# A change to a kernel

A Trainium2 kernel in raw Bass. Each change is traced through the code before it is run; then its result is given, and at the end why.

## The inputs

From the reference program:

~~~python
D_MODEL = 1024
BATCH = 1
SEQ = 256
DEPTH = 1
CHUNK = 64
Q_BLOCK = 128
HEAD_DIM = 64
H_DIFF = 4
H_FOX = 6
H_CHUNK = 6
N_PREV_CHUNKS = 8
REL_CLIP = 128
D_FF = 2816
CONV_WIDTH = 3
PLE_DIM = 256
EPS = 1e-6
NEG_INF = -1e30
W_DIFF = H_DIFF * HEAD_DIM
W_FOX = H_FOX * HEAD_DIM
W_CHUNK = H_CHUNK * HEAD_DIM
MIX_WIDTH = W_DIFF + W_FOX + W_CHUNK
IN_SIZES = (W_DIFF,) * 5 + (W_FOX,) * 3 + (H_FOX,) + (W_CHUNK,) * 3
IN_COLS = sum(IN_SIZES)
IN_SPLITS = tuple(int(c) for c in np.cumsum(IN_SIZES)[:-1])
ALIBI_SLOPES = tuple(2.0 ** (-8.0 * (h + 1) / H_DIFF) for h in range(H_DIFF))
DEPTH_2 = 2
MEM_LEN = 256
N_EVEN = (DEPTH_2 + 1) // 2
N_ODD = DEPTH_2 // 2
MLSTM_HEADS = 4
MLSTM_DQK = 64
MLSTM_DV = 128
MLSTM_CHUNK = 64
GATE_SOFTCAP = 15.0
SB_HEADS = 4
SB_DH = 128
SB_BLOCK = 128
GDN_HEADS = 8
GDN_DK = 128
GDN_DV = 128
GDN_CONV = 4
GDN_CHUNK = 64
XA_HEADS = 4
XA_DH = D_MODEL // XA_HEADS
D_FF_2 = 4 * D_MODEL
ML_QK = MLSTM_HEADS * MLSTM_DQK
AB_OUT = ML_V + SB_W
def setup_inputs(seed=0):
    out = dict(first_inputs(seed))
    for name, value in second_inputs(seed + 1).items():
        if name != "x":
            out[name + "_2"] = value
    return out
def setup_inputs(seed=0):
    import zlib
    import numpy as np
    out = dict(_drawn_inputs(seed))
    spreads = {}
    factors = {'rel_bias': 5.333,
     'conv_b': 3.318,
     'ln_ple': 5.499,
     'mix_norm_2': 3.103,
     'ab_b_i_2': 8.0,
     'ab_head_gain_2': 8.0,
     'c_head_gain_2': 8.0,
     'xa_norm_2': 8.0,
     'mem_norm_2': 8.0,
     'mlp_norm_2': 2.761,
     'final_norm_2': 2.856}
    for name, (base, spread) in spreads.items():
        noise = np.random.default_rng([zlib.crc32(name.encode()), seed]).standard_normal(out[name].shape)
        drawn = base * np.exp(spread * noise) if base else spread * noise
        out[name] = jnp.asarray(drawn.astype(out[name].dtype))
    for name, factor in factors.items():
        out[name] = (out[name] * factor).astype(out[name].dtype)
    return out
~~~

## The kernel

This version passes the check below. Parts that the changes do not touch are left out, as marked.

~~~python
from contextlib import ExitStack
import concourse.bass as bass
from concourse import mybir
P = 128
T = 256
TT = T // P
D = 1024
DC = D // P
EPS = 1e-6
BIG = 1e30
RING = 4
UNIT = 2048
# ... lines 13 to 28 left out
def weight_plan():
# ... lines 30 to 36 left out
    def keys(l, *pieces):
        for i in pieces:
            c0, tiles = KEY_PIECES[l][i]
            plan.append((f"xk{l}_{i}", f"xa_wk{l}", "cols" if tiles == 2 else "half", c0 * P))
    def values(j):
        rows("v", "w_in", DC, 2560 + 256 * j, 256)
# ... lines 43 to 81 left out
def build_two_blocks(nc, I, out):
    plan = weight_plan()
    first_unit = {}
    first_part, unit_of = [], []
# ... lines 86 to 90 left out
    with ExitStack() as ctx:
        def sb(name, shape, dtype=F32):
            return ctx.enter_context(nc.sbuf_tensor(name, shape, dtype))
# ... lines 94 to 127 left out
        PS = ctx.enter_context(nc.psum_tensor("ps", [P, 8, 512], F32))
        G, A = 0, 4
# ... lines 130 to 143 left out
        HT = pair(0, DC)
# ... lines 145 to 153 left out
        s_lo = sem("weights_lo_ready")
        s_used = sem("part_used")
# ... lines 156 to 166 left out
        S = {}
        def named(name):
            if name not in S:
                S[name] = sem(name)
            return S[name]
# ... lines 172 to 176 left out
        def dve_then(ins):
            chain_n["dve"] += 1
            ins.then_inc(s_dve_chain, 1)
            nc.vector.wait_ge(s_dve_chain, chain_n["dve"])
        def pool_then(ins):
            chain_n["pool"] += 1
            ins.then_inc(s_pool_chain, 1)
            nc.gpsimd.wait_ge(s_pool_chain, chain_n["pool"])
        dve, act, pool, pe = nc.vector, nc.scalar, nc.gpsimd, nc.tensor
        def weights_sp(sp, start, end):
            for n, (stage, w, kind, at) in enumerate(plan[start:end], start):
                slot = n % RING
                if n >= RING:
                    sp.wait_ge(s_lo, first_part[n - RING + 1])
# ... lines 191 to 202 left out
        def part_views(p):
            n = unit_of[p]
            f = p - first_part[n]
            r, h, l = raw[:, n % RING, :], WH[:, p % PARTS, :], WL[:, p % PARTS, :]
            if plan[n][2] == "rows":
                return r[:, f * PART:(f + 1) * PART], h, l
            if plan[n][2] == "half":
                r = r[:, 0:PART].rearrange("p (c n) -> p c n", c=DC)
            else:
                r = r.rearrange("p (c n) -> p c n", c=DC)[:, :, f * P:(f + 1) * P]
            return r, h.rearrange("p (c n) -> p c n", c=DC), l.rearrange("p (c n) -> p c n", c=DC)
        split_n = {"act": 0, "dve": 0}
        def split(eng, upto):
            who = "act" if eng is act else "dve"
            for p in range(split_n[who], min(upto + 1, len(unit_of))):
                r, h, l = part_views(p)
                n = unit_of[p]
                if eng is act:
                    act.wait_ge(s_unit[n % RING], 16 * (n // RING + 1))
                    if p >= PARTS:
                        act.wait_ge(s_used, p - PARTS + 1)
                    act.activation(h, r, ACT.Copy).then_inc(s_hi, 1)
                else:
                    dve.wait_ge(s_hi, p + 1)
                    dve.tensor_tensor(l, r, h.bitcast(F32), ALU.subtract).then_inc(s_lo, 1)
                split_n[who] = p + 1
# ... lines 229 to 232 left out
        def cols_part(n, f, rhs, bank, ready=None):
            p = first_part[n] + f
            pe.wait_ge(s_lo, p + 1)
            _r, wh, wl = part_views(p)
# ... lines 237 to 243 left out
            mm.then_inc(s_used, 1)
        def cols_unit(stage, u, rhs, bank, free=None, ready=None):
# ... lines 246 to 250 left out
        def cols_done(eng, stage, u, more=3):
# ... lines 252 to 254 left out
            eng.wait_ge(s_used, last + 1)
# ... lines 256 to 263 left out
        def rows_done(eng, stage, b, more=2):
# ... lines 265 to 268 left out
            else:
                eng.wait_ge(s_used, last_part(stage) + 1)
        def rows_product(stage, lhs, chunks, width=D, base=G, ready=None, free=None, free_tile=None, banks=None):
# ... lines 272 to 276 left out
            for k0 in range(0, chunks - 2 * per, per):
                pe.wait_ge(s_lo, p + 1)
                _r, wh, wl = part_views(p)
# ... lines 280 to 292 left out
                mm.then_inc(s_used, 1)
                p += 1
            pe.wait_ge(s_lo, p + 2)
# ... lines 296 to 301 left out
            for t in range(TT):
                for b in range(nb):
                    for k in last:
                        _r, wh, wl = part_views(p + (k - last[0]) // per)
# ... lines 306 to 309 left out
                        if t == TT - 1 and b == nb - 1 and (k - last[0]) % per == per - 1:
                            mm.then_inc(s_used, 1)
# ... lines 312 to 315 left out
        def first_half_dve(i, t):
            dve.wait_ge(s_stat, 4 * i + 2 * t + 1)
            dve.tensor_scalar(mean0[:, t:t + 1], stat[:, 2 * t:2 * t + 1], 1.0 / D, EPS, ALU.mult,
                              ALU.add).then_inc(s_mean0, 1)
        def norm_stats_act(i, src, ready, scaled=None):
# ... lines 321 to 344 left out
        def raw_turn_act(i, m, gain, ready, power, between=None, before=None):
# ... lines 346 to 364 left out
        def norm_dve(i, src, ready=None):
# ... lines 366 to 380 left out
        def turn_pe(m, src, ready, free=None):
# ... lines 382 to 404 left out
        def turn_dve(m, dst, gain=None, between=None):
            for c2 in range(4):
                dve.wait_ge(s_th, 4 * nth(m) + c2 + 1)
                if gain is None:
                    cc = slice(2 * c2, 2 * c2 + 2)
                    dve.tensor_tensor(dst[1][:, cc, :], PS[:, turn_bank(m) + c2, :].rearrange("p (c n) -> p c n", c=2),
                                      dst[0][:, cc, :].bitcast(F32), ALU.subtract).then_inc(s_tl, 1)
                else:
                    for c in (0, 1):
                        k = 2 * c2 + c
                        ins = dve.scalar_tensor_tensor(
# ... lines 416 to 440 left out
        def resid_add_dve(stage, i, scaled_by=None):
            for b in range(4):
                rows_done(dve, stage, b)
                x = X[:, b // 2, half(b % 2)]
                if scaled_by is None:
                    dve.tensor_tensor(x, PS[:, SUM_BANKS.get(stage, range(4))[b], :], x, ALU.add).then_inc(s_x, 1)
                else:
                    dve.wait_ge(s_rstd, 2 * scaled_by + 2)
                    dve.scalar_tensor_tensor(out=x, in0=PS[:, G + b, :], scalar=rstd[:, b // 2:b // 2 + 1], in1=x,
                                             op0=ALU.mult, op1=ALU.add).then_inc(s_x, 1)
# ... lines 451 to 489 left out
        PIN_t = sb("p_in", [P, TT, 256])
# ... lines 491 to 493 left out
        def consts_pool():
# ... lines 495 to 502 left out
            pool.sem_inc(s_const, 1)
# ... lines 504 to 520 left out
            pool.sem_inc(s_const, 1)
# ... lines 522 to 530 left out
            pool.sem_inc(named("tables"), 1)
# ... lines 532 to 558 left out
        PAIRS = []
# ... lines 560 to 592 left out
        def mix_pe():
# ... lines 594 to 603 left out
            def value_tile(q, t):
                p = first_part[q]
                pe.wait_ge(s_lo, p + 2)
                for k in range(DC):
                    _r, wh, wl = part_views(p + k // 4)
# ... lines 609 to 612 left out
                    if t and k % 4 == 3:
                        mm.then_inc(s_used, 1)
# ... lines 615 to 658 left out
            def weigh(b, s):
# ... lines 660 to 668 left out
                bank, v = pv_bank(b), P * PAIRS[b][4]
# ... lines 670 to 719 left out
        def mix_act():
            def square(q, u):
                act.wait_ge(s_used, first_part[q + 1])
# ... lines 723 to 730 left out
            def value(q, j):
                act.wait_ge(s_used, first_part[q + 1])
# ... lines 733 to 800 left out
        def mix_dve():
# ... lines 802 to 808 left out
            def fg_signs(s, q):
                dve.wait_ge(s_used, s + 1)
# ... lines 811 to 813 left out
                dve.scalar_tensor_tensor(out=FG[:, 2, :], in0=FG[:, 1, :], scalar=2.0, in1=FG[:, 0, :],
                                         op0=ALU.mult, op1=ALU.subtract).then_inc(named("fg_z"), 1)
# ... lines 816 to 828 left out
            def fg_rows():
# ... lines 830 to 833 left out
                dve.sem_inc(named("fg_ready"), 1)
            def low(b):
# ... lines 836 to 851 left out
            def scale_p(b):
# ... lines 853 to 856 left out
                if kind == "diff" and j:
                    dve_then(dve.tensor_scalar(r, r, lam[:, 5:6], None, ALU.mult))
                    for h in range(2):
                        for t, c0, nk in ((0, 0, P), (1, P, T)):
                            ins = dve.scalar_tensor_tensor(out=SN[:, 1, h, c0:c0 + nk], in0=SN[:, 1, h, c0:c0 + nk],
# ... lines 862 to 866 left out
                for t, c0, nk in ((0, 0, P), (1, P, T)):
                    p_t = SN[:, b % 2, :, c0:c0 + nk]
                    ins = dve.tensor_tensor(p_t, p_t, rt[:, :, t].unsqueeze(2).to_broadcast([P, 2, nk]), ALU.mult)
# ... lines 870 to 873 left out
            def out_low(b):
# ... lines 875 to 879 left out
                else:
                    dve.wait_ge(named("om_th"), weighed_before(b) - 1)
                    dve.tensor_tensor(om_t(1, c), o, om_t(0, c).bitcast(F32),
                                      ALU.subtract).then_inc(named("at_o"), 1)
# ... lines 884 to 887 left out
            def sub_low():
                dve.wait_ge(named("sub_th"), 1)
                dve.tensor_tensor(OMT[1], TD.rearrange("p (c n) -> p c n", c=2), OMT[0].bitcast(F32),
                                  ALU.subtract).then_inc(named("sub_tl"), 1)
# ... lines 892 to 943 left out
        def up_act():
# ... lines 945 to 949 left out
            def high(j):
# ... lines 951 to 968 left out
        def up_dve():
            def low(j):
                dve.wait_ge(named("up_gh"), j + 1)
                dve.tensor_tensor(GT[1][:, 2 * j:2 * j + 2, :], GF[:, j % 2, :, :],
                                  GT[0][:, 2 * j:2 * j + 2, :].bitcast(F32), ALU.subtract).then_inc(named("up_gl"), 1)
            for u in range(NUP):
# ... lines 975 to 978 left out
                for tap in (1, 0):
                    lag = 2 - tap
                    for f in range(2):
                        c = conv_cols[:, up_tile(u, f), :]
                        ins = dve.scalar_tensor_tensor(
# ... lines 984 to 1021 left out
        def ple_p_dve():
            dve.wait_ge(named("p_t"), 1)
            dve.tensor_tensor(PTT[1], PS[:, A + 3, :].rearrange("p (c n) -> p c n", c=2), PTT[0].bitcast(F32),
                              ALU.subtract).then_inc(named("p_l"), 1)
# ... lines 1026 to 1043 left out
        def ple_dve():
            for b in range(4):
# ... lines 1046 to 1050 left out
                dve.tensor_tensor(x, x, PG[:, b % 2, :], ALU.add).then_inc(s_x, 1)
# ... lines 1052 to 1192 left out
        def ab_act():
# ... lines 1194 to 1224 left out
            def high(c):
# ... lines 1226 to 1232 left out
            for s in range(NSL + DC - 1):
                split(act, base + s + 3)
                if s < 8 and s % 2:
                    u, tile = s // 2, SQK_TILE[s // 2]
                    act.wait_ge(s_used, base + s + 1)
# ... lines 1238 to 1255 left out
        def ab_dve():
# ... lines 1257 to 1261 left out
            dve.tensor_scalar(R(0), PS[0:4, A + 3, 0:T], gate_p[0:4, 1:2], None, ALU.add).then_inc(named("ab_row"), 1)
            dve_then(dve.tensor_scalar(R(6), PS[32:36, A + 3, 0:T], gate_p[32:36, 2:3], None, ALU.add))
            dve_then(dve.tensor_scalar(R(2), R(6), 0.0, None, ALU.min))
            dve.scalar_tensor_tensor(out=R(3), in0=R(2), scalar=2.0, in1=R(6), op0=ALU.mult,
                                     op1=ALU.subtract).then_inc(named("ab_row"), 1)
# ... lines 1267 to 1278 left out
            dve.sem_inc(named("ab_row"), 1)
            split_through(dve, "ab_g", 4)
            dve.wait_ge(named("ab_log"), 3)
            dve.sem_inc(named("ab_row"), 1)
# ... lines 1283 to 1288 left out
            dve.sem_inc(named("ab_row"), 1)
            def after_first(n):
# ... lines 1291 to 1296 left out
                if n < 4:
                    dve.scalar_tensor_tensor(out=u[:, 0:T], in0=z[:, 0:T], scalar=GC[:, 0, n:n + 1],
                                             in1=neg_ge[:, 0:2, :], op0=ALU.add, op1=ALU.add)
                    dve.scalar_tensor_tensor(out=u[:, T:384], in0=z[:, T:384], scalar=GC[:, 1, n:n + 1],
                                             in1=neg_ge[:, 2, :], op0=ALU.add, op1=ALU.add).then_inc(named("ab_u"), 1)
                else:
                    dve.tensor_tensor(u, z, neg_gt[:, :, :].rearrange("p a b -> p (a b)"),
                                      ALU.add).then_inc(named("ab_u"), 1)
            def after_l(n):
                if n < 4:
# ... lines 1307 to 1311 left out
                    dve.sem_inc(named("ab_w"), 1)
                    dve.sem_inc(named("ab_sec_read"), 1)
                else:
# ... lines 1315 to 1317 left out
                    dve.scalar_tensor_tensor(out=SP3[:, n % 2, :], in0=U3[:, n % 2, :], scalar=0.0,
                                             in1=L3[:, n % 2, :], op0=ALU.max, op1=ALU.add).then_inc(named("ab_sp"), 1)
            def after_second(n):
                dve.wait_ge(named("ab_second"), n + 1)
                dve.wait_ge(named("ab_sp"), n - 3)
                dve.scalar_tensor_tensor(out=U3[:, n % 2, :], in0=PS[:, 5, 0:384], scalar=-1.0,
                                         in1=U3[:, n % 2, :], op0=ALU.mult,
                                         op1=ALU.add).then_inc(named("ab_sec_read"), 1)
# ... lines 1326 to 1337 left out
            def low(c):
                dve.wait_ge(named("ab_th"), c // 2 + 1)
                dve.tensor_tensor(ab_group(1, c), PS[:, 7, :].rearrange("p (c n) -> p c n", c=2),
                                  ab_group(0, c).bitcast(F32), ALU.subtract).then_inc(named("ab_tl"), 1)
            def out_low(n):
                dve.wait_ge(named("ab_oh"), n - 3)
                dve.tensor_tensor(ab_t(1, n), PS[:, 6, 0:T], ab_t(0, n).bitcast(F32),
                                  ALU.subtract).then_inc(named("ab_o"), 1)
# ... lines 1346 to 1367 left out
        def head_squares_dve(o_all, sq, st, heads, told):
# ... lines 1369 to 1372 left out
            dve.sem_inc(named(told), 1)
# ... lines 1374 to 1379 left out
        def gate_gain_pool(gate, gain, heads, sem_name, per_tile, told):
            for t in range(TT):
                pool.wait_ge(named(sem_name), per_tile * (t + 1))
                g = gate[:, t, :].rearrange("p (h d) -> p h d", h=heads)
                pool.tensor_tensor(g, g, gain, ALU.mult).then_inc(named(told), 1)
# ... lines 1385 to 1391 left out
        def key_pe(l, i, bank, free=None):
# ... lines 1393 to 1426 left out
        def xa_pe(l, turn):
# ... lines 1428 to 1457 left out
            def weigh(h):
# ... lines 1459 to 1464 left out
                bank = (G, G + 1, A, A + 1)[h]
# ... lines 1466 to 1491 left out
            rows_product(f"xo{l}", chunk(XO), DC, ready=ready, free=lambda: pe.wait_ge(named("xa_o"), h0 + 2))
# ... lines 1493 to 1538 left out
        def xa_dve(l):
# ... lines 1540 to 1555 left out
            def out_low(h):
                dve.wait_ge(named("xa_oh"), h0 + h + 1)
                dve.tensor_tensor(XO[1][:, 2 * h:2 * h + 2, :],
                                  PS[:, XO_BANK[h], :].rearrange("p (c n) -> p c n", c=2),
                                  XO[0][:, 2 * h:2 * h + 2, :].bitcast(F32), ALU.subtract).then_inc(named("xa_o"), 1)
# ... lines 1561 to 1591 left out
        def mlp_act(l):
            for u in range(NM1):
# ... lines 1594 to 1599 left out
                act.sem_inc(named("m1_relu"), 1)
# ... lines 1601 to 1622 left out
        LT = view(48 * 256, (2, 2, 8, 64))
        ATC = view(56 * 256, (2, 8, P))
        ATT = view(64 * 256, (2, 8, P))
        YI = view(72 * 256, (2, 8, 64))
        XI = view(76 * 256, (2, 8, 64))
        XT = view(80 * 256, (2, 8, 64))
        XF = view(0, (2, 8, P))
# ... lines 1630 to 1639 left out
        GR = [HN[0:40, 0, T * j:T * (j + 1)] for j in range(4)]
        GS = [HN[0:8, 1, T * j:T * (j + 1)] for j in range(4)]
        CRK, CRQ = GS[1], GS[2]
        RBK = view(44 * 256, (2, T), 8, of=split_arena)
        RBQ = view(46 * 256, (2, T), 8, of=split_arena)
# ... lines 1645 to 1650 stand in the diff
        GCB = sb("gate_cols", [P, TT, 72])
        GE = sb("gate_col_exps", [P, TT, 40])
        GX = sb("chunk_end_exps", [P, 2, 8])
        DG = sb("g_last_diag", [8, 8])
        NEA = sb("a_exp", [40, 1])
        eps128_c = sb("eps128_c", [P, 1])
# ... lines 1657 to 1663 stand in the diff
            pool_then(pool.memset(SGN[32:40, :], 1.0))
            pool_then(pool.tensor_copy(IDP[0:64, :], ident[0:64, 0:64]))
            pool_then(pool.tensor_copy(IDP[64:128, :], ident[64:128, 64:128]))
            pool_then(pool.memset(HSEL[:, :, :], 0.0))
            for h in range(8):
                pool.memset(HSEL[:, h, h:h + 1], 1.0)
            pool_then(pool.memset(LM[:, :, :], 0.0))
            for i in range(LEVELS):
                b = 1 << i
                m = LM[:, i, :].rearrange("p (n h b) -> p n h b", h=2, b=b)[:, :, 1, :]
                n = P // (2 * b)
                pool_then(pool.memset(m, 1.0))
                pool_then(pool.affine_select(out=m, in_=m, compare_op=ALU.is_ge, fill=0.0, base=0,
# ... lines 1677 to 1682 stand in the diff
            return n % 4 // 2, n % 2 * 2
        def tok(c):
            return slice(c * P, (c + 1) * P)
        def c_pe():
            def free(u):
                if u == 3:
                    pe.wait_ge(named("c_row"), 1)
                if u >= 4:
                    pe.wait_ge(named("c_conv"), u - 3)
# ... lines 1692 to 1698 left out
            cols_unit("c_g", 0, HT, G + 3, lambda u: pe.wait_ge(s_x, 4 * 6), turned(9, pe))
# ... lines 1700 to 1705 left out
            for u in range(NCU - 1):
                if u == 10:
                    cols_unit("c_gate0", 0, HT, A)
# ... lines 1709 to 1715 left out
            cols_part(first_unit["c_v"] + 1, 1, HT, G + 3)
            def products(n):
                hg, j0 = heads_at(n)
                r, q0 = (RBK, 8) if n < 4 else (RBQ, 0)
                if n == 0:
                    pe.wait_ge(named("c_silu"), 8)
                    pe.wait_ge(named("c_ge"), 1)
                elif n == 1:
                    pe.wait_ge(named("c_row"), 3)
                elif n == 2:
                    pe.wait_ge(named("c_conv"), NCU)
                elif n == 3:
                    pe.wait_ge(named("c_prep"), 1)
                elif n == 4:
                    pe.wait_ge(named("c_prep"), 4)
                for i in range(2):
                    h = 4 * hg + j0 + i
                    one = SELR[:, h:h + 1].to_broadcast([8, P])
                    for x in range(2):
                        mm = pe.matmul(PS[:, MB[n], i * T:(i + 1) * T], one, r[:, x, :], start=(x == 0),
                                       stop=(x == 1))
                mm.then_inc(named("c_p"), 1)
                for i in range(2):
                    h = 4 * hg + j0 + i
                    for c in range(2):
                        mm = pe.matmul(PS[:, MB[n] + 1, (2 * i + c) * P:(2 * i + c + 1) * P], QKV[:, 8 + h, tok(c)],
                                       QKV[:, q0 + h, tok(c)], start=True, stop=True)
# ... lines 1743 to 1754 stand in the diff
                pe.wait_ge(named("c_silu"), NCU)
                if gi % 2:
                    pe.wait_ge(named("c_scaled"), gi)
                for j in range(4):
                    mm = pe.transpose(PS[:, 1 - gi // 2, j * P:(j + 1) * P], QKV[:, 16 + 4 * hg + j, tok(c)], ident[:, :])
                mm.then_inc(named("c_turn"), 1)
            def key_turn(gi):
                hg, c = divmod(gi, 2)
                if gi == 0:
                    pe.wait_ge(named("c_scaled"), 4)
# ... lines 1765 to 1771 stand in the diff
            def blocks(bank, lhs, rhs, told, rows=(0, 1)):
                for s in range(2):
                    for m in range(8):
                        for hg in range(2):
                            b = hg ^ s
                            if b not in rows:
                                continue
                            r = slice(64 * b, 64 * b + 64)
                            mm = pe.matmul(PS[r, bank + hg, 64 * m:64 * m + 64], lhs(r, hg, m), rhs(r, hg, m),
                                           start=True, stop=True)
                            if m == 7 and (s == 1 or len(rows) == 1):
                                mm.then_inc(named(told), 1)
            products(0)
            products(1)
            products(2)
            gate_part(2)
            products(3)
            gate_part(3)
            pe.wait_ge(named("c_lt"), 2)
# ... lines 1791 to 1822 stand in the diff
                mm.then_inc(named("c_ym"), 1)
# ... lines 1824 to 1831 stand in the diff
                mm.then_inc(named("c_pm"), 1)
            def quad(out, terms):
                for j in range(4):
                    for i, (l, r) in enumerate(terms):
                        mm = pe.matmul(out(j), l(j), r(j), start=(i == 0), stop=(i == len(terms) - 1))
                return mm
            def in_bank(b):
                return lambda j: PS[:, b, j * P:(j + 1) * P]
            def cells(first, hg, c):
                return lambda j: QKV[:, first + 4 * hg + j, tok(c)]
            def tiles(of, hg, first=0):
# ... lines 1843 to 1849 stand in the diff
                quad(in_bank(4 + hg), [(cells(8, hg, 1), tiles(XF, hg, 4))]).then_inc(named("c_chunk_pe"), 1)
            for hg in range(2):
                pe.wait_ge(named("c_chunk_dve"), 1 + hg)
                quad(in_bank(6 + hg), [(cells(8, hg, 0), tiles(VN0, hg))]).then_inc(named("c_chunk_pe"), 1)
# ... lines 1854 to 1857 left out
            for hg in range(2):
                pe.wait_ge(named("c_chunk_act"), 1 + hg)
                pe.wait_ge(named("c_chunk_act"), 3 + hg)
                quad(in_bank(4 + hg), [(tiles(XF, hg, 4), cells(16, hg, 1)), (tiles(NW, hg), tiles(S1, hg))]
                     ).then_inc(named("c_chunk_pe"), 1)
            for hg in range(2):
                pe.wait_ge(named("c_chunk_dve"), 3 + hg)
                pe.wait_ge(named("c_qd"), 1 + hg)
# ... lines 1866 to 1889 left out
        def c_act():
            def silu(u):
                act.wait_ge(named("c_conv"), u + 1)
# ... lines 1893 to 1906 left out
            for u in range(NCU):
                if u == 10:
                    cols_done(act, "c_gate0", 0)
                    act.activation(SGT[:, 0:2, :], PS[:, A, :].rearrange("p (c n) -> p c n", c=2),
                                   ACT.Copy).then_inc(named("c_ge"), 1)
# ... lines 1912 to 1923 left out
            def decays(n):
                act.wait_ge(named("c_e"), n + 1)
                act.activation(TE[:, n % 2, :, :], TE[:, n % 2, :, :], ACT.Exp).then_inc(named("c_dec"), 1)
            def query_decay(hp):
                act.activation(TQ[:, 2 * hp:2 * hp + 2, :],
                               PS[:, MB[4 + hp], :].rearrange("p (i c n) -> p i c n", i=2, c=2)[:, :, 1, :],
                               ACT.Exp).then_inc(named("c_tq"), 1)
            def gate_evac(u):
                act.wait_ge(s_used, GP0 + 2 * u + 2)
                act.activation(SGT[:, 2 * u:2 * u + 2, :], PS[:, u % 2, :].rearrange("p (c n) -> p c n", c=2),
                               ACT.Copy).then_inc(named("c_ge"), 1)
            def values(gi):
                hg, c = divmod(gi, 2)
                act.wait_ge(named("c_turn"), gi + 1)
                for j in range(4):
                    ins = act.activation(QKV[:, 16 + 4 * hg + j, tok(c)], PS[:, 1 - gi // 2, j * P:(j + 1) * P], ACT.Copy,
                                         scale=GE[:, c, 4 * hg + j:4 * hg + j + 1])
# ... lines 1941 to 1954 stand in the diff
            decays(1)
            decays(2)
            split(act, GP0 + 5)
            decays(3)
            act.wait_ge(named("c_row"), 3)
            act.activation(GE[:, :, :], GCB[:, :, 32:72], ACT.Exp).then_inc(named("c_log"), 1)
            act.activation(GX[:, 1, :], GX[:, 0, :], ACT.Exp).then_inc(named("c_log"), 1)
            act.wait_ge(named("c_log"), 6)
            split(act, GP0 + 6)
            gate_evac(1)
# ... lines 1965 to 1989 stand in the diff
                act.wait_ge(named("c_chunk_pe"), 3 + hg)
                act.activation(NW[:, hg, :, :], PS[:, 4 + hg, :].rearrange("p (h n) -> p h n", h=4), ACT.Copy,
                               scale=-1.0).then_inc(named("c_chunk_act"), 1)
            for hg in range(2):
# ... lines 1994 to 1996 left out
            act.wait_ge(named("c_ge"), 4)
# ... lines 1998 to 2008 left out
            def out_high(b):
                act.wait_ge(named("c_gated"), 2 * b + 2)
                act.activation(HT[0][:, 2 * b:2 * b + 2, :], OTM[:, b, :].rearrange("p (c n) -> p c n", c=2),
# ... lines 2012 to 2019 left out
            split(act, GP0 + 12)
            out_high(2)
            out_high(3)
            split(act, GP0 + 13)
            key_evac(1, 0, act, 4)
        def c_pool():
            for i in range(8):
                pool.wait_ge(named("c_silu"), i + 1)
                if i >= 2:
                    pool.wait_ge(named("l2_ss"), i - 1)
                q = QKV[:, TILE[i]:TILE[i] + 2, :]
# ... lines 2031 to 2040 stand in the diff
            for lvl in range(2):
# ... lines 2042 to 2060 stand in the diff
            pool_then(ins)
            pool.sem_inc(named("c_xt0"), 1)
            query_pool(1)
        def query_pool(hg):
            pool.wait_ge(named("c_tq"), 2 * hg + 2)
            pool.wait_ge(named("c_p"), 12 + 4 * hg)
            q = QKV[:, 4 * hg:4 * hg + 4, P:T]
            pool.tensor_tensor(q, q, TQ[:, 4 * hg:4 * hg + 4, :], ALU.mult).then_inc(named("c_qd"), 1)
        def c_dve():
            def conv(u):
                cols_done(dve, *unit_at(u))
                dve.wait_ge(named("c_tap"), u + 1)
                for tap in (2, 1, 0):
                    lag = 3 - tap
                    for f in range(2):
                        ins = dve.scalar_tensor_tensor(
                            out=CC[:, u % 4, f, lag:T], in0=PS[:, G + u % 4, f * T:(f + 1) * T - lag],
                            scalar=cconv_cols[:, TILE[u] + f, tap:tap + 1], in1=CC[:, u % 4, f, lag:T], op0=ALU.mult,
                            op1=ALU.add)
                    if tap:
                        dve_then(ins)
                ins.then_inc(named("c_conv"), 1)
            cols_done(dve, "c_g", 0)
            dve_then(dve.tensor_scalar(GR[0], PS[0:40, G + 3, 0:T], SGN[:, 0:1], gate_p[0:40, 4:5], ALU.mult, ALU.add))
            dve_then(dve.tensor_scalar(GR[1], GR[0], 0.0, None, ALU.min))
            dve.scalar_tensor_tensor(out=GR[2], in0=GR[1], scalar=2.0, in1=GR[0], op0=ALU.mult,
                                     op1=ALU.subtract).then_inc(named("c_row"), 1)
            dve.memset(GAB[:, :], 0.0)
            def gate_rows():
# ... lines 2090 to 2113 left out
                dve.sem_inc(named("c_row"), 1)
# ... lines 2115 to 2121 left out
            dve.sem_inc(named("c_row"), 1)
            conv(NCU - 1)
            def exponents(n):
                hg, j0 = heads_at(n)
                dve.wait_ge(named("c_p"), 2 * n + 1)
                for i in range(4):
                    h, c = 4 * hg + j0 + i // 2, i % 2
                    ins = dve.scalar_tensor_tensor(out=TE[:, n % 2, i, :], in0=PS[:, MB[n], i * P:(i + 1) * P],
                                                   scalar=GCB[:, c, h:h + 1], in1=neg_ge[:, 0, :],
                                                   op0=ALU.subtract, op1=ALU.add)
                ins.then_inc(named("c_e"), 1)
            def decayed(n):
                hg, j0 = heads_at(n)
                dve.wait_ge(named("c_dec"), n + 1)
                dve.wait_ge(named("c_p"), 2 * n + 2)
                out = (ATC if n < 4 else ATT)[:, hg, :, :].rearrange("p (c j) n -> p j c n", c=2)[:, j0:j0 + 2, :, :]
                dve_then(dve.tensor_tensor(out, PS[:, MB[n] + 1, :].rearrange("p (i c n) -> p i c n", i=2, c=2),
                                           TE[:, n % 2, :, :].rearrange("p (i c) n -> p i c n", i=2), ALU.mult))
                dve.sem_inc(named("c_prep"), 1)
            def eight(bank, r=slice(0, P)):
                return PS[r, bank, :].rearrange("p (m n) -> p m n", m=8)
            exponents(0)
            exponents(1)
            decayed(0)
            exponents(2)
            decayed(1)
            exponents(3)
            decayed(2)
            decayed(3)
            split(dve, GP0 + 5)
            split(dve, GP0 + 6)
            idb = IDP[:, :].unsqueeze(1).to_broadcast([P, 8, 64])
            for hg in range(2):
                dve.wait_ge(named("c_ym"), 1 + hg)
                dve_then(dve.scalar_tensor_tensor(out=XI[:, hg, :, :], in0=eight(6 + hg), scalar=-1.0, in1=idb,
                                                  op0=ALU.mult, op1=ALU.add))
                dve.sem_inc(named("c_x"), 1)
            exponents(4)
# ... lines 2160 to 2193 stand in the diff
            for hg in range(2):
                dve.wait_ge(named("c_chunk_pe"), 1 + hg)
                dve.tensor_copy(VN0[:, hg, :, :], quad(6 + hg)).then_inc(named("c_chunk_dve"), 1)
            for hg in range(2):
                dve.wait_ge(named("c_chunk_pe"), 7 + hg)
                dve.tensor_copy(VN1[:, hg, :, :], quad(4 + hg)).then_inc(named("c_chunk_dve"), 1)
            def gate_out(b):
                dve.wait_ge(named("c_rs"), b + 1)
                dve_then(dve.tensor_tensor(OTM[:, b, :], PS[:, b, :], ORS[:, b, :], ALU.mult))
                dve.sem_inc(named("c_gated"), 1)
# ... lines 2204 to 2208 left out
            def out_low(b):
                dve.wait_ge(named("c_oh"), b + 1)
                dve.tensor_tensor(HT[1][:, 2 * b:2 * b + 2, :], OTM[:, b, :].rearrange("p (c n) -> p c n", c=2),
                                  HT[0][:, 2 * b:2 * b + 2, :].bitcast(F32), ALU.subtract).then_inc(named("c_ol"), 1)
# ... lines 2213 to 2218 left out
            split(dve, GP0 + 12)
# ... lines 2220 to 2403 left out
    for at, cols in ((0, wi[:, 2432:2438]), (128, ab[:, 1536:1540]), (160, ab[:, 1540:1544]),
                     (256, cw[:, 4096:4104]), (288, cw[:, 4104:4112])):
# ... lines 2406 to 2431 left out
    I = {n: nc.dram_tensor(f"in_{n}", a.shape, _mybir.dt.from_np(a.dtype), kind="ExternalInput").ap()
         for n, a in arrays.items()}
# ... lines 2434 to 2437 left out
~~~

## The check

Each version is built for the chip and then run in the instruction-level simulator with its race detector on. The run must end, and the outputs must be finite and agree with the reference within bounds. A version can fail by a data race, a semaphore race, a deadlock, NaN or inf, wrong values, a read of memory that it has not written, or a refusal by the build. The simulator fills memory that was never written with NaN and refuses most reads of bytes that still belong to an earlier tile. The race detector takes semaphore waits and drains, with what follows from them, as order. Queue order serves between TensorE's matmuls and transposes, except in the row-tile case below; on another engine it does not order a compute instruction's write after an earlier compute instruction's read, whatever the distance. It also counts as data races, when nothing orders them, two engines on one PSUM bank and 32-partition quadrant, reads included; two matmuls from different row tiles of one tiling mode into one bank and quadrant; and two Pool instructions in which different Q7 cores both read or both write the same 16 partitions, the cores being counted from each operand's start partition. A wait on an engine's compute instruction covers its earlier compute instructions. Most reads of SBUF or PSUM bytes last written under another tensor's name are refused, padding included.

## Change 1, to the kernel above

~~~diff
--- before.py
+++ after.py
@@ -1645,6 +1645,7 @@
         SELR = sb("head_rows", [8, 8], F32R)
         LEVELS = 6
         LM = sb("level_masks", [P, LEVELS, P])
+        HV = [PIN_t[:, :, :].rearrange("p t (m n) -> p (t m) n", m=4), sb("horner", [P, 8, 64])[:, :, :]]
         IDP = sb("ident_blocks", [P, 64])
         HSEL = sb("head_select", [P, 8, 8])
         SGN = sb("gate_sign", [40, 1])
@@ -1657,7 +1658,8 @@
         SQUARES_AFTER = {4: (0, 1), 5: (2,), 6: (3,), 8: (4, 5), 9: (6, 7)}
         ROWS_AFTER = 9
         GP0 = first_part[first_unit["c_gate"]] - 2
-        MB = (4, 6, 2, 4, 4, 4, 4, 4)
+        MB = (4, 6, 2, 4, 4, 6, 6, 4)
+        STEPS = ((0, 3), (3, 8), (8, 13), (13, 15), (15, 18), (18, 23), (23, 28), (28, 32))
         def c_consts_pool():
             pool.memset(eps128_c[:, :], P * EPS)
             pool_then(pool.memset(SGN[:, :], -1.0))
@@ -1677,6 +1679,8 @@
                                              pattern=[[-2 * b, n], [0, b]], channel_multiplier=1))
                 pool_then(pool.affine_select(out=m, in_=m, compare_op=ALU.is_ge, fill=0.0, base=b - 1,
                                              pattern=[[2 * b, n], [0, b]], channel_multiplier=-1))
+                if i in (2, 4):
+                    pool_then(pool.tensor_tensor(LM[:, i - 1, :], LM[:, i - 1, :], LM[:, i, :], ALU.add))
         def unit_at(u):
             return ("c_qkv", u) if u < 10 else ("c_v", u - 10)
         def heads_at(n):
@@ -1743,12 +1747,28 @@
                 mm.then_inc(named("c_p"), 1)
             def gate_part(i):
                 u, f = divmod(i, 2)
-                if f == 0 and u == 3:
-                    pe.wait_ge(named("c_ge"), 2)
-                    pe.wait_ge(named("c_scaled"), 2)
-                elif f == 0:
+                if f == 0:
                     pe.wait_ge(named("c_conv"), 11 - u)
                 cols_part(first_unit["c_gate"] + u - 1, f, HT, u % 2)
+            def gate_steps(g):
+                for kk in range(*STEPS[g]):
+                    i, k = 4 + kk // DC, kk % DC
+                    u, f = divmod(i, 2)
+                    p = first_part[first_unit["c_gate"]] + i - 2
+                    if k == 0:
+                        if f == 0:
+                            pe.wait_ge(named("c_conv"), 11 - u)
+                        if i == 6:
+                            pe.wait_ge(named("c_ge"), 2)
+                            pe.wait_ge(named("c_scaled"), 2)
+                        pe.wait_ge(s_lo, p + 1)
+                    _r, wh, wl = part_views(p)
+                    o = PS[:, u % 2, f * T:(f + 1) * T]
+                    for x, (w, h) in enumerate(((wh, HT[0]), (wh, HT[1]), (wl, HT[0]))):
+                        mm = pe.matmul(o, w[:, k, :], h[:, k, :], start=(k == 0 and x == 0),
+                                       stop=(k == DC - 1 and x == 2))
+                    if k == DC - 1:
+                        mm.then_inc(s_used, 1)
             def value_turn(gi):
                 hg, c = divmod(gi, 2)
                 pe.wait_ge(named("c_ge"), 2 + gi // 2)
@@ -1765,7 +1785,7 @@
                 elif gi == 1:
                     pe.wait_ge(named("c_ge"), 4)
                 else:
-                    pe.wait_ge(named("c_scaled"), gi + 3)
+                    pe.wait_ge(named("c_scaled"), 6)
                 for j in range(4):
                     mm = pe.transpose(PS[:, gi % 2, j * P:(j + 1) * P], QKV[:, 8 + 4 * hg + j, tok(c)], ident[:, :])
                 mm.then_inc(named("c_turn"), 1)
@@ -1791,32 +1811,59 @@
             pe.wait_ge(named("c_prep"), 2)
             blocks(6, lambda r, hg, m: LT[r, 0, hg, m, :], lambda r, hg, m: ident[r, r], "c_ym")
             products(4)
-            for lvl in range(1, LEVELS):
-                pe.wait_ge(named("c_x"), 2 * lvl)
-                pe.wait_ge(named("c_lt"), 2 * lvl + 2)
-                blocks(2, lambda r, hg, m: LT[r, lvl % 2, hg, m, :], lambda r, hg, m: XI[r, hg, m, :], "c_ym")
-                if lvl < 5:
-                    if lvl > 1:
-                        products(3 + lvl)
-                    gate_part(3 + lvl)
-                    value_turn(lvl - 1)
-                    pe.wait_ge(named("c_prep"), 4 + lvl)
-                    pe.wait_ge(named("c_tq"), lvl)
-                else:
-                    key_turn(0)
-                    key_turn(1)
-                pe.wait_ge(named("c_ya"), lvl)
-                pe.wait_ge(named("c_yb"), lvl)
-                if lvl == 1:
+            lt = lambda i: lambda r, hg, m: LT[r, i, hg, m, :]
+            xi = lambda r, hg, m: XI[r, hg, m, :]
+            xt = lambda r, hg, m: XT[r, hg, m, :]
+            y = lambda r, hg, m: YI[r, hg, m, :]
+            v = lambda r, hg, m: HV[hg][r, m, :]
+            for n in range(2):
+                pe.wait_ge(named("c_x"), 2 * n + 2)
+                pe.wait_ge(named("c_lt"), 2 * n + 4)
+                blocks(2, lt((1, 0)[n]), xi, "c_ym")
+                if n:
+                    pe.wait_ge(named("c_xt"), 6)
+                products(5 + n)
+                gate_steps(4 * n)
+                pe.wait_ge(named("c_ya"), n + 1)
+                pe.wait_ge(named("c_yb"), n + 1)
+                if n == 0:
                     pe.wait_ge(named("c_xt0"), 2)
-                else:
-                    pe.wait_ge(named("c_xt"), 2 * (lvl - 1))
-                xt = lambda r, hg, m: XT[r, hg, m, :]
-                y = lambda r, hg, m: YI[r, hg, m, :]
-                blocks(4, xt, y, "c_pm", (0, 1) if lvl < 5 else (0,))
-                blocks(6, y, xt, "c_qm")
+                    pe.wait_ge(named("c_prep"), 5)
+                    pe.wait_ge(named("c_tq"), 1)
+                blocks(4, y, xt, "c_pm")
+                if n == 0:
+                    value_turn(0)
+                gate_steps(4 * n + 1)
+                pe.wait_ge(named("c_xt"), 6 * n + 2)
+                pe.wait_ge(named("c_prep"), 6 + n)
+                pe.wait_ge(named("c_tq"), 2 + n)
+                blocks(6, y, v, "c_qm")
+                if n == 1:
+                    value_turn(2)
+                gate_steps(4 * n + 2)
+                pe.wait_ge(named("c_xt"), 6 * n + 4)
+                blocks(4, v, y, "c_pm")
+                blocks(6, y, v, "c_qm")
+                if n == 0:
+                    value_turn(1)
+                else:
+                    pe.wait_ge(named("c_x"), 6)
+                    products(7)
+                gate_steps(4 * n + 3)
+            pe.wait_ge(named("c_lt"), 8)
+            blocks(2, lt(1), xi, "c_ym")
+            value_turn(3)
+            key_turn(1)
+            key_turn(0)
+            pe.wait_ge(named("c_ya"), 3)
+            pe.wait_ge(named("c_yb"), 3)
+            pe.wait_ge(named("c_xt"), 12)
+            pe.wait_ge(named("c_prep"), 8)
+            pe.wait_ge(named("c_tq"), 4)
+            blocks(4, xt, y, "c_pm", (0,))
+            blocks(6, y, xt, "c_qm")
             for hg in range(2):
-                pe.wait_ge(named("c_x"), 2 * LEVELS - 1 + hg)
+                pe.wait_ge(named("c_x"), 7 + hg)
                 for m in range(8):
                     mm = pe.matmul(PS[64:128, 2 + hg, 64 * m:64 * m + 64], ATC[0:64, hg, m, 64:128], XI[0:64, hg, m, :],
                                    start=True, stop=True)
@@ -1824,8 +1871,8 @@
             key_turn(2)
             key_turn(3)
             for hg in range(2):
-                pe.wait_ge(named(("c_ya", "c_yb")[hg]), LEVELS)
-                pe.wait_ge(named("c_xt"), 2 * LEVELS - 3 + hg)
+                pe.wait_ge(named(("c_ya", "c_yb")[hg]), 4)
+                pe.wait_ge(named("c_xt"), 13 + hg)
                 for m in range(8):
                     mm = pe.matmul(PS[0:64, 4 + hg, 64 * m:64 * m + 64], YI[64:128, hg, m, :],
                                    XF[64:128, hg, m, 64:128], start=True, stop=True)
@@ -1843,7 +1890,7 @@
                 return lambda j: of[:, hg, first + j, :]
             for hg in range(2):
                 pe.wait_ge(named("c_xt0"), 3)
-                pe.wait_ge(named(("c_ya", "c_yb")[hg]), LEVELS + 1)
+                pe.wait_ge(named(("c_ya", "c_yb")[hg]), 5)
                 quad(in_bank(6 + hg), [(tiles(XF, hg), cells(16, hg, 0))]).then_inc(named("c_chunk_pe"), 1)
             pe.wait_ge(named("c_scaled"), 8)
             for hg in range(2):
@@ -1941,14 +1988,14 @@
                 ins.then_inc(named("c_scaled"), 1)
             def keys(gi):
                 hg, c = divmod(gi, 2)
-                act.wait_ge(named("c_turn"), gi + 5)
+                act.wait_ge(named("c_turn"), (6, 5, 7, 8)[gi])
                 for j in range(4):
                     h = 4 * hg + j
                     scale = GE[:, 1, 32 + h:33 + h] if c else GX[:, 1, h:h + 1]
                     ins = act.activation(QKV[:, 8 + h, tok(c)], PS[:, gi % 2, j * P:(j + 1) * P], ACT.Copy, scale=scale)
                 ins.then_inc(named("c_scaled"), 1)
-            def y_high(lvl):
-                act.wait_ge(named("c_ym"), 2 * lvl + 1)
+            def y_high(n):
+                act.wait_ge(named("c_ym"), 2 * n + 3)
                 act.activation(YI[:, 0, :, :], PS[:, 2, :].rearrange("p (m n) -> p m n", m=8),
                                ACT.Copy).then_inc(named("c_ya"), 1)
             decays(0)
@@ -1965,25 +2012,33 @@
             decays(4)
             query_decay(0)
             split(act, GP0 + 7)
-            for lvl in range(1, LEVELS):
-                y_high(lvl)
-                if lvl < 5:
-                    if lvl > 1:
-                        decays(3 + lvl)
-                        query_decay(lvl - 1)
-                    split(act, GP0 + 7 + lvl)
-                    if lvl % 2 == 0:
-                        gate_evac(1 + lvl // 2)
-                    values(lvl - 1)
-                else:
-                    keys(0)
-                    keys(1)
-            act.wait_ge(named("c_ym"), 2 * LEVELS + 1)
+            y_high(0)
+            decays(5)
+            query_decay(1)
+            values(0)
+            split(act, GP0 + 8)
+            values(1)
+            y_high(1)
+            decays(6)
+            query_decay(2)
+            split(act, GP0 + 9)
+            gate_evac(2)
+            values(2)
+            decays(7)
+            query_decay(3)
+            split(act, GP0 + 10)
+            gate_evac(3)
+            y_high(2)
+            values(3)
+            keys(1)
+            keys(0)
+            split(act, GP0 + 11)
+            act.wait_ge(named("c_ym"), 9)
             act.activation(YI[64:128, 0, :, :], PS[64:128, 2, :].rearrange("p (m n) -> p m n", m=8),
                            ACT.Copy).then_inc(named("c_ya"), 1)
             keys(2)
             keys(3)
-            act.wait_ge(named("c_pm"), 2 * LEVELS - 1)
+            act.wait_ge(named("c_pm"), 11)
             act.activation(XF[0:64, 0, :, 64:128], PS[0:64, 4, :].rearrange("p (m n) -> p m n", m=8), ACT.Copy,
                            scale=-1.0).then_inc(named("c_ya"), 1)
             for hg in range(2):
@@ -2031,10 +2086,10 @@
                 pool.tensor_tensor(SQL[:, i % 2, :].rearrange("p (c n) -> p c n", c=2), q, q,
                                    ALU.mult).then_inc(named("l2_sq"), 1)
             idb = IDP[:, :].unsqueeze(1).to_broadcast([P, 8, 64])
-            def masked(lvl, hg):
+            def masked(lvl, i, hg):
                 for b in range(2):
                     r = slice(64 * b, 64 * b + 64)
-                    ins = pool.tensor_tensor(LT[r, lvl % 2, hg, :, :], ATC[r, hg, :, r],
+                    ins = pool.tensor_tensor(LT[r, i, hg, :, :], ATC[r, hg, :, r],
                                              LM[r, lvl, r].unsqueeze(1).to_broadcast([64, 8, 64]), ALU.mult)
                 ins.then_inc(named("c_lt"), 1)
             pool.wait_ge(named("c_silu"), NCU)
@@ -2042,19 +2097,18 @@
                 for hg in range(2):
                     if lvl == 0:
                         pool.wait_ge(named("c_prep"), 2 * hg + 2)
-                    masked(lvl, hg)
+                    masked(lvl, lvl, hg)
             for hg in range(2):
                 pool.wait_ge(named("c_lt"), 4)
                 pool_then(pool.tensor_tensor(XT[:, hg, :, :], idb, LT[:, 0, hg, :, :], ALU.subtract))
                 pool.sem_inc(named("c_xt0"), 1)
-            for lvl in range(2, LEVELS):
+            for n, lvl in enumerate((3, 5)):
                 for hg in range(2):
-                    pool.wait_ge(named("c_ym"), 2 * (lvl - 2) + hg + 1)
-                    masked(lvl, hg)
-                if lvl == 4:
-                    pool.wait_ge(named("c_lt"), 10)
-                    query_pool(0)
-                    pool.wait_ge(named("c_qd"), 1)
+                    pool.wait_ge(named("c_ym"), 2 * n + hg + 1)
+                    masked(lvl, n, hg)
+            pool.wait_ge(named("c_lt"), 8)
+            query_pool(0)
+            pool.wait_ge(named("c_qd"), 1)
             pool.wait_ge(s_used, GP0 + 8)
             for hg in range(2):
                 ins = pool.memset(XF[64:128, hg, :, 0:64], 0.0)
@@ -2160,34 +2214,43 @@
             decayed(4)
             split(dve, GP0 + 7)
             low, high = slice(0, 64), slice(64, P)
-            for lvl in range(1, LEVELS):
-                dve.wait_ge(named("c_ym"), 2 * lvl + 2)
+            def y_low(n):
+                dve.wait_ge(named("c_ym"), 2 * n + 4)
                 dve.tensor_copy(YI[:, 1, :, :], eight(3)).then_inc(named("c_yb"), 1)
-                if 1 < lvl < 5:
-                    exponents(3 + lvl)
-                    decayed(3 + lvl)
-                if lvl < 5:
-                    split(dve, GP0 + 7 + lvl)
-                r = slice(0, P) if lvl < 5 else low
+            def less(told, at, bank, minuend, out, ready, r=slice(0, P)):
                 for hg in range(2):
-                    dve.wait_ge(named("c_pm"), 2 * (lvl - 1) + hg + 1)
-                    dve_then(dve.tensor_tensor(XI[r, hg, :, :], XI[r, hg, :, :], eight(4 + hg, r), ALU.subtract))
-                    dve.sem_inc(named("c_x"), 1)
-                for hg in range(2):
-                    dve.wait_ge(named("c_qm"), 2 * (lvl - 1) + hg + 1)
-                    if lvl == 1:
-                        dve.wait_ge(named("c_xt0"), 1 + hg)
-                    if lvl < 5:
-                        dve_then(dve.tensor_tensor(XT[:, hg, :, :], XT[:, hg, :, :], eight(6 + hg), ALU.subtract))
-                        dve.sem_inc(named("c_xt"), 1)
-                    else:
-                        dve.wait_ge(s_used, GP0 + 8)
-                        dve.tensor_tensor(XF[high, hg, :, 64:128], XT[high, hg, :, :], eight(6 + hg, high), ALU.subtract)
-                        dve.tensor_tensor(XF[low, hg, :, 0:64], XT[low, hg, :, :], eight(6 + hg, low),
-                                          ALU.subtract).then_inc(named("c_xt"), 1)
-            dve.wait_ge(named("c_ym"), 2 * LEVELS + 2)
+                    dve.wait_ge(named(told), at + hg + 1)
+                    dve_then(dve.tensor_tensor(out(hg)[r], minuend(hg)[r], eight(bank + hg, r), ALU.subtract))
+                    dve.sem_inc(named(ready), 1)
+            xi = lambda hg: XI[:, hg, :, :]
+            xt = lambda hg: XT[:, hg, :, :]
+            v = lambda hg: HV[hg]
+            for n in range(2):
+                y_low(n)
+                exponents(5 + n)
+                if n == 0:
+                    dve.wait_ge(named("c_xt0"), 2)
+                less("c_pm", 4 * n, 4, xt, v, "c_xt")
+                decayed(5 + n)
+                split(dve, GP0 + 8 + n)
+                less("c_qm", 4 * n, 6, xt, v, "c_xt")
+                less("c_pm", 4 * n + 2, 4, xi, xi, "c_x")
+                less("c_qm", 4 * n + 2, 6, xt, xt, "c_xt")
+            exponents(7)
+            y_low(2)
+            decayed(7)
+            split(dve, GP0 + 10)
+            less("c_pm", 8, 4, xi, xi, "c_x", low)
+            for hg in range(2):
+                dve.wait_ge(named("c_qm"), 9 + hg)
+                dve.wait_ge(s_used, GP0 + 8)
+                dve.tensor_tensor(XF[high, hg, :, 64:128], XT[high, hg, :, :], eight(6 + hg, high), ALU.subtract)
+                dve.tensor_tensor(XF[low, hg, :, 0:64], XT[low, hg, :, :], eight(6 + hg, low),
+                                  ALU.subtract).then_inc(named("c_xt"), 1)
+            split(dve, GP0 + 11)
+            dve.wait_ge(named("c_ym"), 10)
             dve.tensor_copy(YI[high, 1, :, :], eight(3, high)).then_inc(named("c_yb"), 1)
-            dve.wait_ge(named("c_pm"), 2 * LEVELS)
+            dve.wait_ge(named("c_pm"), 12)
             dve.tensor_scalar(XF[low, 1, :, 64:128], eight(5, low), -1.0, None, ALU.mult).then_inc(named("c_yb"), 1)
             def quad(bank):
                 return PS[:, bank, :].rearrange("p (h n) -> p h n", h=4)
~~~

### Trace

1. Hunks in order.
   - `HV`: `PIN_t` viewed as [P,8,64], plus new `horner` (2 KiB per partition).
   - `MB[5]`, `MB[6]` move from bank 4 to 6; `STEPS` cuts 32 k-steps.
   - `LM[1] += LM[2]`, `LM[3] += LM[4]`.
   - `gate_steps` replaces `gate_part(4..7)`; banks 0 and 1, `s_lo`, `s_used`.
   - `key_turn` waits; the PE level loop becomes two Horner rounds and a last level (`c_ym`, `c_pm`, `c_qm`, `c_x`, `c_xt`, `c_lt`).
   - ACT order, `keys` counts, `y_high`; Pool `masked(lvl, i, hg)`; DVE `less`, `y_low`.

2. Arithmetic. With X=`XI`, X^T=`XT` and Y=L·X, the old level step is X − XY. After level 0 the blocks are 2 wide, and levels 1+2 join four of them, so (XL)^4 = 0 and the series needs three applications. `blocks(4, y, xt)` gives Y^T X^T, and `less(... xt, v ...)` stores v = X^T − Y^T X^T. `blocks(6, y, v)` yields the second v = X^T − Y^T v. Then `blocks(4, v, y)` is V·Y, subtracted from `XI`, and `blocks(6, y, v)` is its transpose, subtracted from `XT`. That makes three terms. Levels 3+4 follow with 8-wide blocks, and level 5 is a single step. The masks are disjoint, and each sum is made after both masks are finished under `pool_then`. The arithmetic holds.

3. `LT` slots. The first loop fills slot 0 (level 0) and slot 1 (1+2): `c_lt` 4. Is slot 0 overwritten while read? `masked(3, 0, hg)` waits `c_ym` hg+1, after `blocks(6, LT 0, ident)`, and Pool's own `XT` reads end in `pool_then`. `masked(5, 1, hg)` waits `c_ym` 3 and 4, which `blocks(2, lt(1))` posts. PE takes `lt((1, 0)[n])` at `c_lt` 4 and 6, then `lt(1)` at 8. Closed.

4. Counters.
   - `c_ym`: 2 initially, 4, 6, 8, then 9/10; `y_high` waits 3, 5, 7 and `y_low` 4, 6, 8.
   - `c_pm`: 2, 4, 6, 8; `blocks` with rows (0,) posts one per hg: 9, 10; the last loop 11, 12.
   - `c_qm`: 2, 4, 6, 8, 10; DVE asks `4n`, `4n+2`, then 9+hg.
   - `c_xt`: six per round, 12, then 13/14. `c_x`: 2, 4, 6, then 7/8.
   - `c_ya` and `c_yb`: three, then 4 and 5.
   Every printed constant agrees.

5. `v` is written twice per round. Does DVE overwrite it while PE reads? The second write waits `c_qm` 4n+hg+1, posted by hg's last matmul of the first `blocks(6, y, v)`. PE rereads only after `c_xt` 6n+4. Round 1's first write follows DVE's waits on `c_qm` 3, 4, which cover the last reads. The first `XT` read on DVE has `dve.wait_ge(named("c_xt0"), 2)`. `XI` and `XT` are rewritten only after the second `c_pm` and `c_qm`.

6. `PIN_t` reuse. Its block-1 use ended in the PE transposes behind `p_t`, on which `ple_p_dve` waits, so DVE is ordered after that use. The name is unchanged, and each half of `HV` is written in full before PE reads it. `horner` likewise. The SBUF total cannot be formed from the printed lines; the growth is 2 KiB.

7. Banks 6 and 7. `products(5)` follows `c_x` 2, when DVE has read the `c_ym` 1/2 result. `blocks(6, y, v)` waits `c_prep` 6 and `c_tq` 2, so `decayed(5)` (bank 7) and `query_decay(1)` (bank 6) have ended; `exponents(5)` ended before its `c_e`. `products(6)` waits `c_xt` 6, the last reads of 6/7, and the next blocks wait `c_prep` 7, `c_tq` 3.

8. Banks 4 and 5. Round 0 waits `c_prep` 5, `c_tq` 1. The second `blocks(4)` follows `c_xt` 4. Round 1 follows `c_x` 4. `products(7)` follows `c_x` 6, and the last `blocks(4)` waits `c_prep` 8, `c_tq` 4. The PSUM page of the Trainium skill makes any two engines on one bank and quadrant a collision, reads included; these waits separate them. Row-tile changes within `blocks` need no wait: b=0 writes partitions 0–63 and b=1 64–127, which are different quadrants.

9. Banks 2 and 3: each `blocks(2)` follows the earlier `c_ya` and `c_yb` waits; ACT reads bank 2, DVE bank 3.

10. `gate_steps`. Steps 0–7 are part 4, 8–15 part 5 (bank 0), 16–23 part 6, 24–31 part 7 (bank 1). The PSUM page says a first matmul clears bits over the whole bank and quadrants: could an interleaved transpose clear an open group? While bank 0 is open, up to step 15, `value_turn(0)` and `(1)` write bank 1. Bank 1 opens at step 16 behind `c_ge` 2 and `c_scaled` 2. `value_turn(2)` then writes bank 0 behind `c_ge` 3, after `gate_evac(2)`. Part 7's start comes once part 6 is complete. Closed.

11. Turns. `value_turn(3)` posts 4, `key_turn(1)` 5 behind `c_ge` 4, `key_turn(0)` 6 behind `c_scaled` 4. `keys` waits (6, 5, 7, 8)[gi], matching the swap. `key_turn(2)` and `(3)` need `c_scaled` 6, both banks evacuated. The key overwrites follow all `products` in PE order.

12. Deadlock, round 0. PE needs `y_high(0)`, `y_low(0)`, `decayed(4)`, `query_decay(0)`: all behind `c_ym` 3/4 or earlier. ACT's `values(0)` needs `value_turn(0)`, which needs only `c_ge` 2. `split(act, GP0 + 8)` waits on a `s_used` count through `PARTS`, whose value is left out. The old order is consistent with 4, which asks for part 4; that part ends in `gate_steps(1)`, before PE's wait on `c_xt` 2. DVE's `split(dve, GP0 + 8)` then proceeds, and `value_turn(1)` needs `values(0)` only.

13. Round 1. `gate_steps(4)` needs `values(1)`, which needs `value_turn(1)`, already issued. `split(act, GP0 + 9)` and `gate_evac(2)` need part 5, ended at step 15. `GP0 + 10` needs part 6 under the same `PARTS`, ended at step 23. `gate_evac(3)` needs step 31, issued before `blocks(2, lt(1))`, so ACT reaches `y_high(2)`. DVE's `exponents(7)` and `y_low(2)` follow in PE's order. No cycle.

14. Pool. `query_pool(0)` waits `c_tq` 2 and `c_p` 12 (products 4 and 5 done), and `XF` still waits `s_used` GP0 + 8. `TE[n % 2]` is rewritten only after `decayed(n - 2)` under `dve_then`.

15. Weighing. No printed line leaves an access unordered or a count short. The riskiest new access is DVE's second write of `v`, closed by its `c_qm` wait. What remains is the unseen SBUF total and `PARTS`. The forecast is a pass.

Verdict before the run: it passes the check (chance of passing: 85 in 100).

### Result

The version passed the check. It also gave the right result on a Trainium2 chip.

## Why change 1 passed

A near version failed with a data race:

~~~text
PsumBankConflict: PSUM bank conflict (core 0): PE WRITE(ps) and the earlier Activation READ(ps) both use PSUM bank 0, partitions 0-31, and nothing orders them: the earlier instruction is Activation instruction #771 and engine PE is only synchronized with Activation instructions through #767.
Prior Instruction I-11771 : ACT Activation out=[dt.float32@arena_set+6912:[[21504, 128], [1, 128]]] in=[dt.float32@ps_set+384:[[4096, 128], [1, 128]], 0, dt.float32@chunk_end_exps_set+11:[[16, 128], [1, 1]], 0] func=ActivationFunctionType.Copy  update:S[c_scaled]++1
[cut]
~~~

From that version to this one:

~~~diff
--- before.py
+++ after.py
@@ -1786,5 +1786,5 @@
                     pe.wait_ge(named("c_ge"), 4)
                 else:
-                    pe.wait_ge(named("c_scaled"), gi + 3)
+                    pe.wait_ge(named("c_scaled"), 6)
                 for j in range(4):
                     mm = pe.transpose(PS[:, gi % 2, j * P:(j + 1) * P], QKV[:, 8 + 4 * hg + j, tok(c)], ident[:, :])
~~~

The easiest place to break was the reordered key turns on banks 0 and 1. ACT now runs `values(3)`, `keys(1)`, `keys(0)`, so `c_scaled` reaches 4, then 5, then 6. `key_turn(2)` writes bank `gi % 2` = 0, which `keys(0)` reads. Only the sixth increment covers that read.

The line `pe.wait_ge(named("c_scaled"), 6)` waits for it; it also serves `key_turn(3)` on bank 1, read earlier by `keys(1)`.

The near version kept `gi + 3`, which gives 5 for `key_turn(2)`. That proves only `keys(1)`. Its message fits: the earlier ACT instruction #771 reads `ps_set+384`, bank 0, j = 3, with scale at `chunk_end_exps_set+11`, which is `GX[:, 1, 3]`, used in `keys(0)`. PE is ordered only through #767, likely the last activation of `keys(1)`, four instructions earlier. The PE write is not named in the printed part; it is likely the transpose of `key_turn(2)`. In the old order, `keys(0)` then `keys(1)`, the count 5 did stand for `keys(0)`, so the line was right there.

The deciding rule is in the check and the PSUM page: PE and ACT may not be on one bank and quadrant unordered.

The trace in hindsight. The forecast was right. Step 11 decided it: `key_turn(2)` and `(3)` "need `c_scaled` 6, both banks evacuated", though it did not say that 5 would now mean `keys(1)`, and step 15 called another access the riskiest.

Step 9 is false: "each `blocks(2)` follows the earlier `c_ya` and `c_yb` waits". The first comes before any; `c_x` 2, which follows `decayed(2)` on DVE, frees banks 2 and 3.

Step 12 is false: `value_turn(0)` "needs only `c_ge` 2". It also waits `c_silu` NCU, and `value_turn(1)` waits these besides `c_scaled` 1.

Steps 12 and 13 rested on `PARTS`, and step 6 on unprinted `p_in` lines and the space total; the pass settles these doubts.

To carry over. When a change reorders the instructions that increment a shared semaphore, recount at every wait on it which instruction each count now stands for, and check that this instruction is the one that last read the PSUM bank about to be written, or a later compute instruction of the same engine.
